# A change to a kernel

A Trainium2 kernel in raw Bass. Each change is traced through the code before it is run; then its result is given, and at the end why.

## The inputs

From the reference program:

~~~python
D_MODEL = 1024
BATCH = 1
SEQ = 512
DEPTH = 1
D_RNN = 1536
LRU_HEADS = 16
LRU_HEAD_DIM = D_RNN // LRU_HEADS
CONV_WIDTH = 4
LRU_C = 8.0
D_S5 = D_MODEL
S5_GROUP = 16
S5_GROUPS = D_S5 // S5_GROUP
S5_STATE = 64
S5_CHUNK = 128
SPLITS = (D_RNN, 2 * D_RNN, 2 * D_RNN + D_S5, 2 * D_RNN + D_S5 + D_MODEL)
D_IN = 2 * D_RNN + D_S5 + 2 * D_MODEL
N_EXPERTS = 64
TOP_K = 8
N_EXPERT_GROUPS = 8
TOPK_GROUPS = 4
D_EXPERT = 256
ROUTED_SCALE = 2.5
EXPERT_CHUNK = 8
D_PLE = 256
LN_EPS = 1e-5
ALPHA = (2 * DEPTH) ** 0.25
BETA = (8 * DEPTH) ** -0.25
kernel_name = 'hybrid_rglru_s5_moe_deepnorm'
~~~

The reference program's inputs, by name, type and shape:

~~~text
x: float32 [1, 512, 1024]
p: float32 [1, 1, 512, 256]
w_in: float32 [1, 1024, 6144]
conv_w: float32 [1, 4, 1536]
conv_b: float32 [1, 1536]
lru_wa: float32 [1, 16, 96, 96]
lru_ba: float32 [1, 16, 96]
lru_wx: float32 [1, 16, 96, 96]
lru_bx: float32 [1, 16, 96]
lru_lambda: float32 [1, 1536]
w_lru_out: float32 [1, 1536, 1024]
s5_a_re: float32 [1, 64, 64]
s5_a_im: float32 [1, 64, 64]
s5_b_re: float32 [1, 64, 64, 16]
s5_b_im: float32 [1, 64, 64, 16]
s5_c_re: float32 [1, 64, 16, 64]
s5_c_im: float32 [1, 64, 16, 64]
s5_d: float32 [1, 1024]
s5_log_dt: float32 [1, 64]
w_glu: float32 [1, 1024, 2048]
b_glu: float32 [1, 2048]
w_out: float32 [1, 1024, 1024]
ln1_g: float32 [1, 1024]
ln1_b: float32 [1, 1024]
router_w: float32 [1, 1024, 64]
router_bias: float32 [1, 64]
moe_w_gate: float32 [1, 64, 1024, 256]
moe_w_up: float32 [1, 64, 1024, 256]
moe_w_down: float32 [1, 64, 256, 1024]
shared_w_gate: float32 [1, 1024, 256]
shared_w_up: float32 [1, 1024, 256]
shared_w_down: float32 [1, 256, 1024]
ple_w: float32 [1, 256, 1024]
ple_gate_w: float32 [1, 1024, 1024]
ple_gate_b: float32 [1, 1024]
ln2_g: float32 [1, 1024]
ln2_b: float32 [1, 1024]
~~~

## The kernel

This version passes the check below. Parts that the changes do not touch are left out, as marked.

~~~python
import concourse.bass as bass
from concourse import mybir
from contextlib import ExitStack
import math
P = 128
T = 512
TT = T // P
D = 1024
KD = D // P
D_RNN = 1536
MR = D_RNN // P
NB = 4
ML = MR // NB
CB = ML * P
HD = 96
# ... lines 16 to 19 left out
NC = T // L
# ... lines 21 to 33 left out
OV = (T * K - E) // SL
NT = E + OV
LEVELS = (T - 1) // SL
NOROW = 2 * T
# ... lines 38 to 50 left out
def decoder_layer(nc, A, out):
# ... lines 52 to 59 left out
    with ctx:
        COLS = 53200
        arena = ctx.enter_context(nc.sbuf_tensor("arena", [P, COLS], f32))
        arena_at = nc.sbuf_base - 4 * COLS
        banks = [ctx.enter_context(nc.psum_tensor(f"bank{i}", [P, 512], f32)) for i in range(8)]
        def dram(name, shape, dt=f32):
            return nc.dram_tensor(name, shape, dt, kind="Internal").ap()
        u_dram = dram("u_dram", (T, D))
        k_dram = dram("k_dram", (NB, GB, GP, (2 * L - 1) * GP))
        x1_dram = dram("x1_dram", (T, D))
        acc_dram = dram("acc_dram", (T, D))
        def sem(name):
            return ctx.enter_context(nc.semaphore(name))
        top = [0]
        def at(off, cols, rows_=P):
            assert off + cols <= COLS, (off, cols)
            return arena[0:rows_, off:off + cols]
        def new(cols, rows_=P):
            off = top[0]
            top[0] += cols
            return at(off, cols, rows_)
        def part(name, off, n, width):
            assert off % 8 == 0 and off + n * width <= COLS
            t = nc.alloc_sbuf_tensor_at(name, (P, n * width), f32r, offset=arena_at + 4 * off)
            return t[:, :].rearrange("p (k t) -> p k t", k=n)
# ... lines 85 to 88 left out
        def tile_parts(name, offs):
            return [part(f"{name}{k}", o, 1, T)[:, 0] for k, o in enumerate(offs)]
        ident = new(P)
        ones = new(P)
        strict = new(P)
        chan = new(112)
        c_lru = new(2 * MR)
        lnt = new(8 * MR)
        eps_t = new(8)
        x_off = top[0]
        xT = new(KD * T).rearrange("p (k t) -> p k t", k=KD)
        late = top[0]
        xH = tile_parts("x_high", [late + k * T for k in range(KD)])
        xL = tile_parts("x_low", [x_off + k * T for k in range(KD)])
        new(KD * T)
        ylru_off = top[0]
        ylru = new(MR * T).rearrange("p (m t) -> p m t", m=MR)
        ys_off = top[0]
        ysT = new(KD * T).rearrange("p (m t) -> p m t", m=KD)
        mid = top[0]
        wa_at = [mid + m * 2 * KD * P for m in range(ML)]
        new(ML * 2 * KD * P)
# ... lines 111 to 120 stand in the diff
        bT = new(2 * GP * NQ).rearrange("p (c q j) -> p c q j", c=2, j=GP)
        cT = new(2 * GP * NQ).rearrange("p (c q j) -> p c q j", c=2, j=GP)
        pw = new((L + 1) * 2 * NQ).rearrange("p (j c q) -> p j c q", j=L + 1, c=2)
        misc = new(5 * NQ).rearrange("p (v q) -> p v q", v=5)
        dT = new(G, GP)
        dI = new(GB * GP, GP).rearrange("p (g j) -> p g j", g=GB)
        qc_off = top[0]
        Q = new(2 * QB * (L + 1) * GP).rearrange("p (c q j o) -> p c q j o", c=2, q=QB, j=L + 1)
        r_off = top[0]
        R = new(2 * QB * P).rearrange("p (c q x) -> p c q x", c=2, q=QB)
        uy_off = top[0]
        U2 = at(uy_off, L * GB * GP, NC).rearrange("p (l x) -> p l x", l=L)
        Y2 = U2
        new(L * GB * GP)
        Kp = at(r_off, GB * (2 * L - 1) * GP, GP).rearrange("p (g x) -> p g x", g=GB)
        rt_off = top[0]
# ... lines 137 to 142 stand in the diff
        new(2 * QB * NC + 4 * QB - 4 * NQ)
        Et = at(ys_off, NB * 2 * QB * NC).rearrange("p (b c q n) -> p b c q n", b=NB, c=2, q=QB)
        hp_off = top[0]
        hp = new(2 * QB * (NC + 1)).rearrange("p (c q n) -> p c q n", c=2, q=QB)
        mag = new(QB * NC).rearrange("p (q n) -> p q n", q=QB)
        tq = QB * (L + 1) * GP
        tmp_off = top[0]
        new(2 * tq)
        tA = at(tmp_off, tq)
        tB = at(tmp_off + tq, tq)
        t5 = [at(tmp_off + n * QB * NC, QB * NC).rearrange("p (q n) -> p q n", q=QB) for n in range(4)]
        te4 = [at(ylru_off + (ML + 2 * n) * T, NQ * NC // 2).rearrange("p (b q n) -> p b q n", b=NB, q=QB) for n in range(4)]
        wu = at(ylru_off, KD * D).rearrange("p (k c) -> p k c", k=KD)
        xtok0 = at(r_off, TT * D).rearrange("p (t d) -> p t d", t=TT)
        usb = at(rt_off, TT * D).rearrange("p (t d) -> p t d", t=TT)
        braw = at(lru_off, 2 * NS * 2 * GP, NQ).rearrange("p (c x j) -> p c x j", c=2, j=GP)
        craw = [at(o, GP * P, NQ).rearrange("p (j x) -> p j x", j=GP) for o in (lru_off + 4096, ylru_off + 8192)]
        rows = at(tmp_off, P, 112)
# ... lines 161 to 169 left out
        b0 = late + (MR + KD) * T
        b1 = b0 + WB
        m_off = b0 + 2 * WB
        merged = at(m_off, KD * T).rearrange("p (m t) -> p m t", m=KD)
        sg_off = m_off + KD * T
        sg = [[at(sg_off + (5 * n + j) * T, T) for j in range(5)] for n in range(2)]
        tail = sg_off + 10 * T
        wb_at = [mid, mid + PB, tail, tail + PB]
        wb = [at(o, MR * P).rearrange("p (k c) -> p k c", k=MR) for o in wb_at]
        wb_lo = [part(f"wb_low{n}", o, MR, P) for n, o in enumerate(wb_at)]
        wb_hi = [part(f"wb_high{n}", o + MR * P, MR, P) for n, o in enumerate(wb_at)]
        lH_off = mid + 2 * PB
        lH = tile_parts("lru_high", [lH_off + k * T for k in range(MR)])
        lL = tile_parts("lru_low", [ylru_off + k * T for k in range(MR)])
        yH = tile_parts("s5_high", [s5_off + k * T for k in range(KD - 1)] + [lH_off + MR * T])
        yL = tile_parts("s5_low", [ys_off + k * T for k in range(KD)])
        x1 = at(tail, TT * D).rearrange("p (t d) -> p t d", t=TT)
        x1T = at(late + 4096, KD * T).rearrange("p (k t) -> p k t", k=KD)
# ... lines 188 to 191 left out
        pT = at(b1 + 9216, 2 * T).rearrange("p (k t) -> p k t", k=2)
# ... lines 193 to 197 left out
        gu_raw = [plain(f"gate_up{n}", o, 2 * KD, F) for n, o in enumerate(gu_at)]
# ... lines 199 to 201 left out
        dn = [plain(f"down{n}", o, 2, D) for n, o in enumerate(dn_at)]
# ... lines 203 to 206 left out
        xe_hi = part("rows_high", tail + 4096, KD, SL)
        xe_lo = part("rows_low", tail + 4096 + KD * SL, KD, SL)
        gu_hi = [part(f"gate_up_high{n}", o, 2, w)[:, :, 0:KD * F].rearrange("p w (k f) -> p w k f", k=KD)
                 for n, (o, w) in enumerate(((x_off, KD * F), (b1 + 8192, sg_off - b1 - 8192)))]
        gu_lo = [part(f"gate_up_low{n}", o, 2 * KD, F) for n, o in enumerate(gu_at)]
        heT = [at(b1 + 10240 + 512 * n, SL) for n in range(2)]
        heT_hi = [part(f"hidden_high{n}", b1 + 10336 + 512 * n, 1, SL)[:, 0] for n in range(2)]
        heT_lo = [part(f"hidden_low{n}", b1 + 10432 + 512 * n, 1, SL)[:, 0] for n in range(2)]
        dn_hi = [part(f"down_high{n}", o, 1, D)[:, 0] for n, o in enumerate((sg_off + 4 * D, m_off))]
        dn_lo = [part(f"down_low{n}", o, 1, D)[:, 0] for n, o in enumerate(dn_at)]
# ... lines 217 to 244 left out
        texcol = sc(2719, 1)
        tilef = sc(2720, TT * K).rearrange("p (t k) -> p t k", t=TT)
        inf_ = sc(2752, TT * K).rearrange("p (t k) -> p t k", t=TT)
        place, sixteens = (sc(1744 + 64 * n, 2 * TT * K).rearrange("p (v t k) -> p v t k", v=2, t=TT) for n in range(2))
        slotD = sc(400, 2 * SL, NT)
        idxT = sc(2800, NT, SL)
        gateT = sc(2906, NT, SL)
        idxcol = sc(3012, 5, SL)
        eqt = at(b0 + 6144, TT * K * E).rearrange("p (t k e) -> p t k e", t=TT, k=K)
        eqp = at(x_off, TT * K * E).rearrange("p (t k e) -> p t k e", t=TT, k=K)
        pair = at(x_off + 2048, TT * EG * EG).rearrange("p (t a b) -> p t a b", t=TT, a=EG)
        pair2 = at(x_off + 2304, TT * EG * EG).rearrange("p (t a b) -> p t a b", t=TT, a=EG)
        in_tile = [at(x_off + t * K * NT, K * NT).rearrange("p (k n) -> p k n", k=K) for t in range(TT)]
        at_slot = [at(o, 2 * K * SL).rearrange("p (v k s) -> p v k s", v=2, k=K)
                   for o in (late, late + 2 * K * SL, sg_off, b0 + 6144)]
        s_x = [sem(f"x_tile_loaded{t}") for t in range(TT)]
        names = """ple_val wu2_loaded scaled last_ready rows_added col_seen sc_col  acc_stored slot_col  U2_turned b_val  rows_loaded s5_loaded bc_loaded wu_loaded const_ready xT_put xT_act xT_dve rows_put rows_kept
            bc_put bc_kept u_put u_kept u_stored dar_ready polar_ready
# ... lines 263 to 269 stand in the diff
            x1T_put x1T_kept pT_put pT_kept router_put score_ready mask_ready rows_zeroed
            picks_ready table_put table_kept tokT_put idx_ready ple_put pg_biased pg_sig ple_done
            sh_put sh_silu sh_hid sh_hT_put sh_hT sh_y_put sh_done texp_ready
            xT_e_put xT_e_high xT_e_low g_e_put silu_e hid_e hT_e_put hT_e_kept y_e_put y_e_act y_e_dve
             hT_e_high dn_e_high dn_e_low
             gu_e_high gu_e_low
             o_w         o_y_kept o_put o_act o_dve
            over_done out_ready out_stored""".split()
        S = {n: sem(n) for n in names}
        s_w = [sem(f"weights_loaded{n}") for n in range(4)]
        s_wgu = [sem(f"expert_in{u}") for u in range(4)]
        s_wdn = [sem(f"expert_down{u}") for u in range(4)]
        s_gath = [sem(f"rows_gathered{u}") for u in range(4)]
        def need(eng, name, v):
            if v > 0:
                eng.wait_ge(S[name], v)
        def wait(eng, s, v):
            if not isinstance(v, int) or v > 0:
                eng.wait_ge(s, v)
        block = ctx.enter_context(nc.Block())
        def bc(ap, axis, n):
            shape = list(ap.shape)
            shape.insert(axis, n)
            return ap.unsqueeze(axis).to_broadcast(shape)
        w_in, w_glu, w_lo, w_out = A["w_in"][0], A["w_glu"][0], A["w_lru_out"][0], A["w_out"][0]
        x_tok = A["x"][0].rearrange("(t p) d -> p t d", p=P)
        w_in_k = w_in.rearrange("(p k) c -> p k c", k=KD)
        w_glu_k = w_glu.rearrange("(k p) c -> p k c", p=P)
        w_lo_k = w_lo.rearrange("(k p) c -> p k c", p=P)
        X_COL, G_COL, U_COL, GA_COL, GB_COL = 0, D_RNN, 2 * D_RNN, 2 * D_RNN + D, 2 * D_RNN + 2 * D
        PIECES = []
        for h in range(CB // HD):
            r0 = h * HD
            while r0 < (h + 1) * HD:
# ... lines 304 to 312 stand in the diff
            for t in range(TT):
                sp.dma_start(xtok0[:, t, :], x_tok[:, t, :]).then_inc(s_x[t], 16)
            srcs = [(A["conv_w"][0].rearrange("w (m p) -> (w m) p", p=P), 4 * MR)]
            srcs += [(A[n][0].rearrange("(m p) -> m p", p=P), MR) for n in ("conv_b",)]
            srcs += [(A[n][0].rearrange("h j -> (h j)").rearrange("(m p) -> m p", p=P), MR) for n in ("lru_ba", "lru_bx")]
            srcs += [(A["lru_lambda"][0].rearrange("(m p) -> m p", p=P), MR)]
            srcs += [(A["b_glu"][0].rearrange("(m p) -> m p", p=P), 2 * KD)]
            r0 = 0
            for src, n in srcs:
                sp.dma_start(rows[r0:r0 + n, :], src).then_inc(S["rows_loaded"], 16)
                r0 += n
            sp.dma_start(drow, A["s5_d"][0].rearrange("(g j) -> g j", j=GP)).then_inc(S["rows_loaded"], 16)
            sp.dma_start(p_are, A["s5_a_re"][0].rearrange("(q h) n -> q (h n)", h=2)).then_inc(S["s5_loaded"], 16)
            sp.dma_start(p_aim, A["s5_a_im"][0].rearrange("(q h) n -> q (h n)", h=2)).then_inc(S["s5_loaded"], 16)
            sp.dma_start(ldt[:, 0:2], A["s5_log_dt"][0].rearrange("(q h) -> q h", h=2)).then_inc(S["s5_loaded"], 16)
            sp.dma_start(wu[:, :, 0:512], w_in_k[:, :, U_COL:U_COL + 512]).then_inc(S["wu_loaded"], 16)
            for c, n in enumerate(("s5_b_re", "s5_b_im")):
                sp.dma_start(braw[:, c].rearrange("p x j -> p (x j)"),
                             A[n][0].rearrange("(q h) n j -> q (h n j)", h=2)).then_inc(S["bc_loaded"], 16)
            for c, n in enumerate(("s5_c_re", "s5_c_im")):
# ... lines 333 to 336 left out
            def load_a(col, b, m):
                c0 = col + b * CB + m * P
                sp.dma_start(wa[m], w_in_k[:, :, c0:c0 + P]).then_inc(s_w[m], 16)
            def load_bd(b):
                for g, n in enumerate(("lru_wa", "lru_wx")):
                    for h, i0, cnt_, t, p0 in PIECES:
                        sp.dma_start(bd[p0:p0 + cnt_, g, t, h * HD:(h + 1) * HD],
                                     A[n][0, b * (CB // HD) + h, i0:i0 + cnt_, :]).then_inc(S["bd_loaded"], 16)
# ... lines 345 to 357 left out
            for b in range(NB):
# ... lines 359 to 365 left out
                sp.dma_start(k_dram[b].rearrange("g j x -> j g x"), Kp).then_inc(S["k_stored"], 16)
                sp.wait_ge(S["k_stored"], 16 * (b + 1))
                need(sp, "Y_put", 2 * b)
# ... lines 369 to 372 left out
                if b + 1 < NB:
# ... lines 374 to 376 left out
                    sp.wait_ge(S["gates_put"], 2 * ML * (b + 1))
# ... lines 378 to 380 left out
            B_SRC = ((w_in_k, GA_COL), (w_in_k, GB_COL), (w_glu_k, D), (w_glu_k, 0))
            for n in range(5 * KD):
                m, w = divmod(n, 5)
# ... lines 384 to 390 left out
                if w < 4:
                    src, c0 = B_SRC[w]
                    sp.dma_start(wb[n % 4][:, 0:KD], src[:, :, c0 + P * m:c0 + P * (m + 1)]).then_inc(s_w[n % 4], 16)
# ... lines 394 to 402 left out
            for v, n in enumerate(("ln1_g", "ln1_b", "ln2_g", "ln2_b", "ple_gate_b")):
# ... lines 404 to 408 left out
            for w, n in enumerate(("shared_w_gate", "shared_w_up")):
# ... lines 410 to 417 left out
            def load_in(e, u, done):
                for w, src in enumerate((w_gate_e, w_up_e)):
# ... lines 420 to 468 left out
        def _(pool):
# ... lines 470 to 480 left out
            nc.gpsimd.memset(bd.rearrange("p g k c -> p (g k c)"), 0.0).then_inc(S["bd_zeroed"], 1)
            def low_part(w, lo, hi, n):
                pool.wait_ge(S["w_high"], n + 1)
                nc.gpsimd.tensor_tensor(lo, w, hi.bitcast(f32), ALU.subtract).then_inc(S["w_split"], 1)
            def low_b(n):
                nk = MR if n % 5 == 4 else KD
                low_part(wb[n % 4][:, 0:nk], wb_lo[n % 4][:, 0:nk], wb_hi[n % 4][:, 0:nk], 2 * MR + n)
            for m in range(ML):
                low_part(wa[m], wa_lo[m], wa_hi[m], m)
            for b in range(NB):
                low_part(wa[0], wa_lo[0], wa_hi[0], ML * (2 * b + 1))
                pool.wait_ge(S["u2_loaded"], 16 * (b + 1))
                if b == 0:
                    pool.wait_ge(S["u_stored"], 16)
                need(pool, "Y_put", 2 * b)
                nc.gpsimd.tensor_copy(U2g.rearrange("c g (l o) -> c l g o", l=L),
                                      U2.rearrange("c l (g o) -> c l g o", g=GB)).then_inc(S["U2_turned"], 1)
                for m in range(1, ML):
                    low_part(wa[m], wa_lo[m], wa_hi[m], ML * (2 * b + 1) + m)
                pool.wait_ge(S["RT_put"], 4 * (b + 1))
                pool.wait_ge(S["U_put"], 2 * (b + 1))
                need(pool, "K_ready", b)
                nc.gpsimd.memset(Kp[:, :, 0:(L - 1) * GP], 0.0)
# ... lines 504 to 509 stand in the diff
                    low_b(0)
                for m in range(ML):
                    pool.wait_ge(S["decay_ready"], ML * b + m + 1)
                    nc.gpsimd.tensor_tensor(ii[:, m], ii[:, m], xc[:, m], ALU.mult).then_inc(S["ix_ready"], 1)
                    pool.drain()
                    nc.gpsimd.tensor_tensor(xc[:, m], aa[:, m], aa[:, m], ALU.mult).then_inc(S["square_ready"], 1)
                if b + 1 < NB:
                    for m in range(1, ML):
                        low_part(wa[m], wa_lo[m], wa_hi[m], ML * (2 * b + 2) + m)
            for n in range(1, 5 * KD):
                low_b(n)
            pool.wait_ge(S["b_val"], 5 * KD)
            nc.gpsimd.memset(ones_e, 1.0)
            nc.gpsimd.iota(iota_e, [[1, E]], base=0, channel_multiplier=0, allow_small_or_imprecise_dtypes=True)
            nc.gpsimd.iota(e128, [[SL, E]], base=0, channel_multiplier=0, allow_small_or_imprecise_dtypes=True)
            nc.gpsimd.iota(iota_s, [[1, NDMA], [NDMA, SL // NDMA]], base=0, channel_multiplier=0,
                           allow_small_or_imprecise_dtypes=True)
# ... lines 527 to 537 left out
            def gather(e, u, n):
# ... lines 539 to 541 left out
                nc.gpsimd.indirect_dma_start(
                    out=xg[u], out_offset=None, in_=x1_dram,
                    in_offset=bass.IndirectOffsetOnAxis(ap=idxcol[:, u:u + 1].bitcast(u32), axis=0),
                    bounds_check=T - 1, oob_is_err=False).then_inc(s_gath[u], 16)
            def add_rows(buf, e, n):
# ... lines 547 to 551 left out
                nc.gpsimd.indirect_dma_start(
                    out=acc_dram, out_offset=bass.IndirectOffsetOnAxis(ap=idxcol[:, 4:5].bitcast(u32), axis=0),
                    in_=yb[buf], in_offset=None, bounds_check=T - 1, oob_is_err=False,
# ... lines 555 to 593 left out
        mm = nc.tensor.matmul
        def mm3(dst, w_hi, w_lo, v_hi, v_lo, start, stop):
            mm(dst, w_hi, v_hi, start=start, stop=False)
            mm(dst, w_hi, v_lo, start=False, stop=False)
            return mm(dst, w_lo, v_hi, start=False, stop=stop)
        @block.tensor
        def _(pe):
# ... lines 601 to 617 left out
            def u_proj(n):
                hf, t = divmod(n, TT)
# ... lines 620 to 624 left out
                for k in range(KD):
                    last = mm(banks[(5 + n) % 8][:, :], xT[:, k, t * P:(t + 1) * P], wu[:, k, hf * 512:(hf + 1) * 512],
# ... lines 627 to 643 left out
            for n, v in enumerate((8, 10, 7, 3, 2)):
# ... lines 645 to 655 left out
            def b_product(v):
                m, j = divmod(v, 5)
                pe.wait_ge(S["w_split"], 2 * MR + v + 1)
                if v == 0:
                    pe.wait_ge(S["gates_kept"], 6 * NB)
                if v == 2:
                    pe.wait_ge(S["yT_kept"], 2 * NB)
                if v >= 8:
                    pm, pj = divmod(v - 8, 5)
# ... lines 665 to 668 left out
                hi, lo = wb_hi[v % 4], wb_lo[v % 4]
                nk = MR if j == 4 else KD
                for k in range(nk):
# ... lines 672 to 674 left out
                    last = mm3(banks[v % 8][:, :], hi[:, k], lo[:, k], vh, vl, k == 0, k == nk - 1)
# ... lines 676 to 680 left out
            for b in range(NB):
                for m in range(1, ML):
                    x_proj(b, m)
                def g_proj(m):
                    if m:
                        pe.wait_ge(S["conv_done"], ML * b + m)
# ... lines 687 to 692 left out
                pe.wait_ge(S["U2_turned"], b + 1)
                if b == 0:
                    pe.wait_ge(S["powers_kept"], 1)
                need(pe, "yT_kept", 2 * b)
# ... lines 697 to 702 left out
                need(pe, "Y_kept", 4 * b)
                for n in range(2 * QB):
                    q, c = divmod(n, 2)
# ... lines 706 to 709 left out
                pe.wait_ge(S["RT_kept"], 4 * (b + 1))
                for q in range(QB):
                    for c in range(2):
                        for h in range(2):
                            hs = slice(h * NS, (h + 1) * NS)
                            last = mm(banks[4 + 2 * h + q // 4][0:GP, (q % 4) * P:(q % 4 + 1) * P],
                                      bT[hs, c, b * QB + q, :], Q[hs, c, q, 0:L, :], start=(c == 0), stop=(c == 1))
                    if q % 4 == 3:
                        last.then_inc(S["K_put"], 1)
                g_proj(1)
                pe.wait_ge(S["K_ready"], b + 1)
                for c in range(2):
                    for q in range(QB):
                        for h in range(2):
                            last = mm(banks[4 + c][h * NS:(h + 1) * NS, q * NC:(q + 1) * NC],
                                      RT[:, q, c, h * NS:(h + 1) * NS], U[:, 2 * q + h, :], start=True, stop=True)
                last.then_inc(S["S_put"], 1)
# ... lines 727 to 743 stand in the diff
                    for h in range(2):
                        mm(y_bank(h, q), U[:, 2 * q + h, :], M[:, 2 * q + h, :], start=(q % 4 == 0), stop=False)
                for j in range(2):
                    for c in range(2):
                        for q in range(4 * j, 4 * j + 4):
                            for h in range(2):
                                hs = slice(h * NS, (h + 1) * NS)
                                last = mm(y_bank(h, q), hp[hs, c, q, 0:NC], Q[hs, c, q, 1:L + 1, :],
                                          start=False, stop=(c == 1 and q % 4 == 3))
                    last.then_inc(S["Y_put"], 1)
                if b + 1 < NB:
                    pe.wait_ge(S["gates_kept"], 6 * (b + 1))
                    x_proj(b + 1, 0)
                else:
                    b_product(0)
                pe.wait_ge(S["Y_kept"], 4 * (b + 1))
                for s in range(2):
# ... lines 761 to 783 left out
            for n in range(2 * TT):
                t, hf = divmod(n, 2)
                if n >= 4:
                    pe.wait_ge(S["res_added"], n - 3)
                for k in range(KD):
                    if n == 0 and k == KD - 1:
                        pe.wait_ge(S["b_done"], KD)
                    last = mm(banks[n % 4][:, :], merged[:, k, t * P:(t + 1) * P], wout[:, k, hf * 512:(hf + 1) * 512],
# ... lines 792 to 797 left out
            def ple_gate(t):
                for hf in range(2):
# ... lines 800 to 803 left out
                    for k in range(KD):
                        last = mm(banks[hf][:, :], x1T[:, k, t * P:(t + 1) * P], pleg[:, k, hf * 512:(hf + 1) * 512],
                                  start=(k == 0), stop=(k == KD - 1))
                    last.then_inc(S["ple_put"], 1)
            def ple_value(t):
# ... lines 809 to 813 left out
                for hf in range(2):
                    for k in range(2):
                        last = mm(banks[2 + hf][:, :], pT[:, k, t * P:(t + 1) * P], plew[:, k, hf * 512:(hf + 1) * 512],
# ... lines 817 to 819 left out
            def sh_in(t):
                for k in range(KD):
                    last = mm(banks[SH_BANKS[t]][:, :], x1T[:, k, t * P:(t + 1) * P], gu[3][:, k, :, :],
                              start=(k == 0), stop=(k == KD - 1))
                last.then_inc(S["sh_put"], 1)
            def route(t):
                pe.wait_ge(S["pT_kept"], 2)
                pe.wait_ge(S["x1T_kept"], 2 * t + 2)
                for k in range(KD):
                    last = mm(banks[6][:, t * E:(t + 1) * E], x1T[:, k, t * P:(t + 1) * P], wrt[:, k, :],
                              start=(k == 0), stop=(k == KD - 1))
                return last
            def ranks():
                pe.wait_ge(S["mask_ready"], 1)
                for t in range(TT):
                    for s in range(t + 1):
                        mm(banks[7][:, t * E:(t + 1) * E], strict if s == t else ones, mask[:, s, :], start=(s == 0), stop=(s == t))
                for s in range(TT):
                    last = mm(banks[7][:, TT * E:(TT + 1) * E], ones, mask[:, s, :], start=(s == 0), stop=(s == TT - 1))
                last.then_inc(S["router_put"], 1)
            def slot_table():
                for t in range(TT):
                    pe.wait_ge(S["picks_ready"], t + 1)
                    for k in range(K):
                        last = mm(banks[6][0:NT, 0:2 * SL], in_tile[t][:, k, :], at_slot[t][:, :, k, :],
                                  start=(t == 0 and k == 0), stop=(t == TT - 1 and k == K - 1))
                mm(banks[7][0:1, 400:448], texcol, ident[:, 0:48], start=True, stop=True).then_inc(S["table_put"], 1)
# ... lines 847 to 874 left out
            def sh_turn(t):
                pe.wait_ge(S["sh_hid"], t + 1)
                need(pe, "sh_hT", t - 1)
# ... lines 878 to 881 left out
            def sh_out(t):
# ... lines 883 to 885 left out
                for hf in range(2):
                    need(pe, "sh_done", 2 * (t - 1) + hf + 1)
                    for k in range(2):
                        last = mm(banks[6 + hf][:, :], hT[t % 2][:, k, :], dn[3][:, k, hf * 512:(hf + 1) * 512],
# ... lines 890 to 914 left out
            def down(i, u):
# ... lines 916 to 920 left out
                for hf in range(2):
                    hs = slice(hf * 512, (hf + 1) * 512)
                    mm3(banks[5 + hf][0:SL, :], heT_hi[u % 2], heT_lo[u % 2], dn_hi[u % 2][:, hs], dn_lo[u % 4][:, hs], True, False)
                    last = mm(banks[5 + hf][0:SL, :], heT[u % 2], dn[u % 4][:, 1, hs], start=False, stop=True)
# ... lines 925 to 955 left out
            with pe.If(n_over > 0):
                with pe.Fori(0, OV) as i:
                    with pe.If(i < n_over):
# ... lines 959 to 966 left out
                        for k in range(KD):
                            last = mm(banks[2][0:SL, :], xgT[:, k, :], gu[0][:, k, :, :], start=(k == 0), stop=(k == KD - 1))
# ... lines 969 to 975 left out
                        for hf in range(2):
                            for k in range(2):
                                last = mm(banks[5 + hf][0:SL, :], ohT[:, k, 0:SL], dn[0][:, k, hf * 512:(hf + 1) * 512],
# ... lines 979 to 982 left out
        def _(act):
            def f(out_, in_, func, **kw):
                return nc.scalar.activation(out_, in_, func, **kw)
            for t in range(TT):
                act.wait_ge(S["xT_put"], 2 * t + 1)
                f(xT[:, 0:4, t * P:(t + 1) * P], banks[2 * t][:, :].rearrange("p (k x) -> p k x", k=4),
                  ACT.Copy).then_inc(S["xT_act"], 1)
# ... lines 990 to 999 left out
            for c in (1, 3):
                act.wait_ge(S["bc_put"], c + 1)
                f((bT if c < 2 else cT)[:, 1].rearrange("p q j -> p j q"), banks[1 + c][:, :].rearrange("p (j q) -> p j q", j=GP),
                  ACT.Copy).then_inc(S["bc_kept"], 1)
            def high_a(m, n):
                act.wait_ge(s_w[m], 16 * (n + 1))
                f(wa_hi[m], wa[m], ACT.Copy).then_inc(S["w_high"], 1)
            def high_b(n):
# ... lines 1008 to 1010 left out
                f(wb_hi[n % 4][:, 0:nk], wb[n % 4][:, 0:nk], ACT.Copy).then_inc(S["w_high"], 1)
# ... lines 1012 to 1014 left out
            for k in range(KD):
                f(xH[k], xT[:, k], ACT.Copy).then_inc(S["high_ready"], 1)
            for n in range(2 * TT):
                hf, t = divmod(n, TT)
                act.wait_ge(S["u_put"], n + 1)
                f(usb[:, t, hf * 512:(hf + 1) * 512], banks[(5 + n) % 8][:, :], ACT.Copy).then_inc(S["u_kept"], 1)
            act.wait_ge(S["lru_c_ready"], 1)
            for b in range(NB):
                for m in range(ML):
                    if m == (2 if b == 0 else 0):
                        high_a(0, 2 * b + 1)
                    ch = ML * b + m
                    act.wait_ge(S["xproj_put"], ML * b + m + 1)
                    need(act, "lru_done", ML * b)
                    f(xc[:, m, :], banks[m][:, :], ACT.Identity, scale=chan[:, 3 * MR + ch:3 * MR + ch + 1],
                      bias=chan[:, 4 * MR + ch:4 * MR + ch + 1]).then_inc(S["conv_begun"], 1)
                for s in range(2):
                    act.wait_ge(S["U_put"], 2 * b + s + 1)
                    f(U[:, 8 * s:8 * s + 8, :].rearrange("p g c -> p (g c)"), banks[4 + s][:, :], ACT.Copy).then_inc(S["U_kept"], 1)
                if b == 0:
                    act.wait_ge(S["u_stored"], 16)
                for j in range(4):
                    act.wait_ge(S["RT_put"], 4 * b + j + 1)
                    f(RT[:, 2 * j:2 * j + 2].rearrange("p q c x -> p (q c x)"), banks[4 + j][:, :], ACT.Copy).then_inc(S["RT_kept"], 1)
                high_a(1, 2 * b + 1)
                high_a(2, 2 * b + 1)
                for m in range(ML):
                    act.wait_ge(S["gproj_put"], ML * b + m + 1)
                    f(ylru[:, ML * b + m, :], banks[G_BANKS[m]][:, :], ACT.Gelu_apprx_tanh).then_inc(S["g_kept"], 1)
                    for n in range(4 if m == 0 else 0):
                        j, h = divmod(n, 2)
# ... lines 1046 to 1058 stand in the diff
                    high_a(1, 2 * b + 2)
                    high_a(2, 2 * b + 2)
                else:
                    high_b(1)
                act.drain()
                for m in range(ML):
                    ch = ML * b + m
                    f(aa[:, m, :], rr[:, m, :], ACT.Exp, scale=c_lru[:, ch:ch + 1])
                    act.drain()
                    f(rr[:, m, :], rr[:, m, :], ACT.Tanh, scale=c_lru[:, MR + ch:MR + ch + 1]).then_inc(S["decay_ready"], 1)
                act.wait_ge(S["k_stored"], 16 * (b + 1))
                for n in range(4):
                    j, h = divmod(n, 2)
                    act.wait_ge(S["Y_put"], 2 * b + j + 1)
                    f(Y2.rearrange("c l (j q h o) -> c j h q l o", j=2, q=4, h=2)[:, j, h],
                      banks[4 + 2 * h + j][0:NC, :].rearrange("c (q l o) -> c q l o", q=4, l=L),
                      ACT.Gelu_apprx_tanh).then_inc(S["Y_kept"], 1)
                for m in range(ML):
                    act.wait_ge(S["mult2_ready"], ML * b + m + 1)
                    f(rr[:, m, :], rr[:, m, :], ACT.Sqrt).then_inc(S["mult_ready"], 1)
                for s in range(2):
                    act.wait_ge(S["yT_put"], 2 * b + s + 1)
                    f(ysT[:, 2 * b + s, :].rearrange("p (c l) -> p l c", l=L),
                      banks[4 + s][:, :].rearrange("p (l c) -> p l c", l=L), ACT.Copy).then_inc(S["yT_kept"], 1)
            act.drain()
            for k in range(KD):
                if k == KD - 1:
                    act.wait_ge(S["lru_done"], MR)
                f(yH[k], ysT[:, k], ACT.Copy).then_inc(S["high_ready"], 1)
# ... lines 1088 to 1090 left out
            for k in range(MR):
                f(lH[k], ylru[:, k], ACT.Copy).then_inc(S["high_ready"], 1)
                if k == 3:
                    high_b(4)
            for n in range(5 * KD):
                m, j = divmod(n, 5)
                if j == 0:
                    need(act, "b_done", m - 1)
                if j < 3:
                    act.wait_ge(S["b_val"], n + 1)
                    kw = {"bias": chan[:, 8 * MR + KD + m:8 * MR + KD + m + 1]} if j == 2 else {}
                    f(sg[m % 2][j], banks[n % 8][:, :], ACT.Sigmoid, **kw).then_inc(S["b_sig"], 1)
                if 0 < n < 5 * KD - 4:
                    high_b(n + 4)
            def x1_kept(t, halves):
                act.wait_ge(S["x1T_put"], t + 1)
                for h in halves:
                    f(x1T[:, 4 * h:4 * h + 4, t * P:(t + 1) * P], banks[4 + h][:, :].rearrange("p (k x) -> p k x", k=4),
                      ACT.Copy).then_inc(S["x1T_kept"], 1)
            for t in range(TT):
                act.wait_ge(S["var_ready"], t + 1)
                f(stats[:, 4 * t + 2:4 * t + 3], stats[:, 4 * t + 1:4 * t + 2], ACT.Sqrt, bias=eps_t[:, 0:1]).then_inc(S["std_ready"], 1)
                if t == 2:
                    act.wait_ge(S["pT_put"], 1)
                    for c in range(2):
                        f(pT[:, c, :], banks[6 + c][:, :], ACT.Copy).then_inc(S["pT_kept"], 1)
# ... lines 1117 to 1120 left out
            f(score.rearrange("p t e -> p (t e)"), banks[6][:, 0:TT * E], ACT.Sigmoid).then_inc(S["score_ready"], 1)
            for t in range(TT):
                act.wait_ge(S["pg_biased"], 2 * t + 2)
                f(tmpd[t % 2], tmpd[t % 2], ACT.Sigmoid).then_inc(S["pg_sig"], 1)
            def rows_high(i, u):
                act.wait_ge(S["xT_e_put"], 4 * i + u + 1)
                for h in range(2):
                    f(xe_hi[:, 4 * h:4 * h + 4], banks[h][:, 0:4 * SL].rearrange("p (k x) -> p k x", k=4),
                      ACT.Copy).then_inc(S["xT_e_high"], 1)
            def gate_up_high(i, u):
                act.wait_ge(s_wgu[u % 4], 32 * i + 32 * (u // 4 + 1))
                wait(act, S["g_e_put"], 4 * i + u - 1)
                for k in range(2):
                    for w in range(2):
                        ks = slice(KD * w + 4 * k, KD * w + 4 * k + 4)
                        f(gu_hi[u % 2][:, w, 4 * k:4 * k + 4], gu_raw[u % 4][:, ks], ACT.Copy).then_inc(S["gu_e_high"], 1)
            def down_high(i, u):
# ... lines 1138 to 1141 left out
                f(dn_hi[u % 2], dn[u % 4][:, 0], ACT.Copy).then_inc(S["dn_e_high"], 1)
            def hid_high(i, u):
                act.wait_ge(S["hT_e_put"], 4 * i + u + 1)
                f(heT_hi[u % 2], banks[4][:, 0:SL], ACT.Copy).then_inc(S["hT_e_high"], 1)
            def y_kept(i, u):
                wait(act, S["rows_added"], 64 * i + 16 * (u - 1))
                act.wait_ge(S["y_e_put"], 4 * i + u + 1)
                f(yb[u % 2][:, 0:512], banks[5][0:SL, :], ACT.Copy).then_inc(S["y_e_act"], 1)
# ... lines 1150 to 1161 left out
            def sh_silu(t):
                act.wait_ge(S["sh_put"], t + 1)
                need(act, "sh_hid", t - 1)
# ... lines 1165 to 1183 left out
            with act.If(n_over > 0):
                with act.Fori(0, OV) as i:
                    with act.If(i < n_over):
                        act.wait_ge(S["o_put"], 4 * i + 1)
                        f(xgT[:, 0:4, :], banks[0][:, 0:4 * SL].rearrange("p (k x) -> p k x", k=4), ACT.Copy).then_inc(S["o_act"], 1)
# ... lines 1189 to 1191 left out
            for t in range(TT):
                act.wait_ge(S["var_ready"], TT + t + 1)
                f(stats[:, 4 * t + 2:4 * t + 3], stats[:, 4 * t + 1:4 * t + 2], ACT.Sqrt, bias=eps_t[:, 0:1]).then_inc(S["std_ready"], 1)
        @block.vector
        def _(dve):
# ... lines 1197 to 1232 left out
            V_.tensor_copy(chan, banks[0][:, 0:112])
            V_.tensor_copy(dT, banks[0][0:GP, P:P + G])
            d()
            lam = chan[:, 7 * MR:8 * MR]
# ... lines 1237 to 1284 left out
            tt(sm[:, 10, :], sm[:, 10, :], sm[:, 11, :], ALU.subtract)
# ... lines 1286 to 1288 left out
            for _ in range(3):
# ... lines 1290 to 1293 left out
                tt(cos, sm[:, 0, :], sm[:, 1, :], ALU.subtract)
                ts(sin, sm[:, 4, :], 2.0, None, ALU.mult)
                d()
            for n in (1, 2, 4):
# ... lines 1298 to 1301 left out
                for c, (f0, f1, op) in enumerate(((cr, ci, ALU.subtract), (ci, cr, ALU.add))):
# ... lines 1303 to 1308 left out
            def low(dst, v, hi, n):
                dve.wait_ge(S["high_ready"], n + 1)
                tt(dst, v, hi.bitcast(f32), ALU.subtract).then_inc(S["low_ready"], 1)
# ... lines 1312 to 1325 left out
            tt(bT[:, 0], w[0], w[1], ALU.subtract)
            tt(bT[:, 1], w[2], w[3], ALU.add)
            d()
            def tables_in(b):
                qs = slice(b * QB, (b + 1) * QB)
                need(dve, "k_stored", 16 * b)
# ... lines 1332 to 1337 left out
                for c, (c0, c1, op) in enumerate(((0, 1, ALU.subtract), (1, 0, ALU.add))):
                    tt(x8, bb[0], pv[c0], ALU.mult)
# ... lines 1340 to 1344 left out
            def tables_out(b):
                qs = slice(b * QB, (b + 1) * QB)
                x, y = (tm.rearrange("p (q j o) -> p q j o", q=QB, j=L + 1) for tm in (tA, tB))
                need(dve, "Y_put", 2 * b)
                cc = [bc(cT[:, c, qs, :], 2, L + 1) for c in range(2)]
                pv = [bc(pw[:, 0:L + 1, k, qs].rearrange("p j q -> p q j"), 3, GP) for k in range(2)]
                for c in range(2):
# ... lines 1352 to 1354 left out
                    if c == 0:
                        tt(Q[:, 0], x, y, ALU.subtract)
                    else:
                        stt(Q[:, 1].rearrange("p q j o -> p (q j o)"), tA, -1.0, tB, ALU.mult, ALU.subtract)
                    d()
                dve.sem_inc(S["Q_ready"], 1)
            def turns():
# ... lines 1362 to 1367 left out
                while n < NC:
# ... lines 1369 to 1378 left out
                    tt(Et[:, :, 0, :, n:2 * n], a0, a1, ALU.subtract)
                    tt(Et[:, :, 1, :, n:2 * n], a2, a3, ALU.add)
                    if 2 * n < NC:
# ... lines 1382 to 1384 left out
                        tt(V[:, 0], V[:, 0], V[:, 3], ALU.subtract)
# ... lines 1386 to 1399 left out
            for b in range(NB):
                for m in range(ML):
                    ch = ML * b + m
                    dve.wait_ge(S["conv_begun"], ch + 1)
                    for s in range(1, 4):
                        wc = (3 - s) * MR + ch
                        ins = stt(xc[:, m, s:], banks[m][:, 0:T - s], chan[:, wc:wc + 1], xc[:, m, s:], ALU.mult, ALU.add)
                        if s < 3:
                            d()
                    ins.then_inc(S["conv_done"], 1)
# ... lines 1410 to 1412 left out
                dve.wait_ge(S["S_put"], b + 1)
# ... lines 1414 to 1422 left out
                tt(a2, a2, a3, ALU.subtract)
# ... lines 1424 to 1428 left out
                hr, hi = hp[:, 0, :, 1:NC + 1], hp[:, 1, :, 1:NC + 1]
# ... lines 1430 to 1432 left out
                tt(hr, a0, a2, ALU.subtract)
# ... lines 1434 to 1437 left out
                tt(hi, a0, a2, ALU.add).then_inc(S["h_ready"], 1)
# ... lines 1439 to 1441 left out
                for m in range(ML):
                    ch = ML * b + m
                    dve.wait_ge(S["square_ready"], ch + 1)
                    stt(rr[:, m], xc[:, m], 1.0, rr[:, m], ALU.add, ALU.mult).then_inc(S["mult2_ready"], 1)
                for m in range(ML):
                    ch = ML * b + m
                    dve.wait_ge(S["mult_ready"], ch + 1)
                    dve.wait_ge(S["ix_ready"], ch + 1)
                    V_.memset(rr[:, m, 0:1], 1.0)
                    d()
                    tt(ii[:, m], ii[:, m], rr[:, m], ALU.mult)
                    d()
                    V_.tensor_tensor_scan(rr[:, m], aa[:, m], ii[:, m], 0.0, ALU.mult, ALU.add)
                    d()
                    dve.wait_ge(S["g_kept"], ch + 1)
                    tt(ylru[:, ch], ylru[:, ch], rr[:, m], ALU.mult).then_inc(S["lru_done"], 1)
# ... lines 1458 to 1465 left out
            for m in range(KD):
# ... lines 1467 to 1469 left out
                stt(s[3], banks[(5 * m + 3) % 8][:, :], chan[:, 8 * MR + m:8 * MR + m + 1], s[2], ALU.add, ALU.mult)
# ... lines 1471 to 1482 left out
            def scale(v, t, gb, n):
# ... lines 1484 to 1486 left out
                ts(v, v, stats[:, 4 * t:4 * t + 1], stats[:, 4 * t + 3:4 * t + 4], ALU.subtract, ALU.mult)
# ... lines 1488 to 1504 left out
            V_.tensor_copy(x1T[:, 4:8, (TT - 1) * P:T], banks[5][:, :].rearrange("p (k x) -> p k x", k=4)).then_inc(S["x1T_kept"], 1)
# ... lines 1506 to 1598 left out
            tt(cbase, ovi, ovc, ALU.subtract)
# ... lines 1600 to 1604 left out
            tt(cbase, cbase, e128, ALU.subtract)
# ... lines 1606 to 1659 left out
            def sh_hid(t):
                dve.wait_ge(S["sh_silu"], t + 1)
                need(dve, "sh_hT_put", t - 1)
# ... lines 1663 to 1672 left out
            def rows_low(i, u):
                for h in range(2):
                    ks = slice(4 * h, 4 * h + 4)
                    dve.wait_ge(S["xT_e_high"], 8 * i + 2 * u + h + 1)
                    tt(xe_lo[:, ks], banks[h][:, 0:4 * SL].rearrange("p (k x) -> p k x", k=4), xe_hi[:, ks].bitcast(f32),
                       ALU.subtract).then_inc(S["xT_e_low"], 1)
            def gate_up_low(i, u):
                for k in range(2):
                    for w in range(2):
                        ks = slice(KD * w + 4 * k, KD * w + 4 * k + 4)
                        dve.wait_ge(S["gu_e_high"], 16 * i + 4 * u + 2 * k + w + 1)
                        tt(gu_lo[u % 4][:, ks], gu_raw[u % 4][:, ks], gu_hi[u % 2][:, w, 4 * k:4 * k + 4].bitcast(f32),
                           ALU.subtract).then_inc(S["gu_e_low"], 1)
# ... lines 1686 to 1689 left out
            def expert(i, u, more=True):
# ... lines 1691 to 1698 left out
                tt(dn_lo[u % 4], dn[u % 4][:, 0], dn_hi[u % 2].bitcast(f32), ALU.subtract).then_inc(S["dn_e_low"], 1)
# ... lines 1700 to 1704 left out
                tt(heT_lo[u % 2], banks[4][:, 0:SL], heT_hi[u % 2].bitcast(f32), ALU.subtract).then_inc(S["hT_e_kept"], 1)
# ... lines 1706 to 1754 left out
def kernel(**inputs):
# ... lines 1756 to 1764 left out
    out = nc.dram_tensor("out_dram", (1, T, D), mybir.dt.float32, kind="ExternalOutput").ap()
# ... lines 1766 to 1768 left out
~~~

## The check

Each version is built for the chip and then run in the instruction-level simulator with its race detector on. The run must end, and the outputs must be finite and agree with the reference within bounds. A version can fail by a data race, a semaphore race, a deadlock, NaN or inf, wrong values, a read of memory that it has not written, or a refusal by the build. The simulator fills memory that was never written with NaN and refuses most reads of bytes that still belong to an earlier tile.

## Change 1, to the kernel above

~~~diff
--- before.py
+++ after.py
@@ -111,10 +111,13 @@
         wa = [at(o, KD * P).rearrange("p (k c) -> p k c", k=KD) for o in wa_at]
         wa_lo = [part(f"wa_low{n}", o, KD, P) for n, o in enumerate(wa_at)]
         wa_hi = [part(f"wa_high{n}", o + KD * P, KD, P) for n, o in enumerate(wa_at)]
+        bd_off = top[0]
         bd = new(2 * ML * CB).rearrange("p (g k c) -> p g k c", g=2, k=ML)
         lru_off = top[0]
         xc = new(ML * T).rearrange("p (m t) -> p m t", m=ML)
+        rr_off = top[0]
         rr = new(ML * T).rearrange("p (m t) -> p m t", m=ML)
+        ii_off = top[0]
         ii = new(ML * T).rearrange("p (m t) -> p m t", m=ML)
         aa = new(ML * T).rearrange("p (m t) -> p m t", m=ML)
         s5_off = top[0]
@@ -137,6 +140,15 @@
         RT = new(2 * QB * P).rearrange("p (q c x) -> p q c x", q=QB, c=2)
         U2g = at(top[0], GB * P, NC).rearrange("p (g x) -> p g x", g=GB)
         M = new(GB * P).rearrange("p (g x) -> p g x", g=GB)
+        bd_hi_a = part("bd_high_a", uy_off + 1792, 2, P)
+        bd_hi_b = part("bd_high_b", rt_off + ML * T, 4, P)
+        bd_hi = [[bd_hi_a[:, 0], bd_hi_b[:, 0], bd_hi_a[:, 1]], [bd_hi_b[:, 1 + m] for m in range(ML)]]
+        bd_sq = [at(bd_off + g * ML * CB, ML * 512).rearrange("p (k x) -> p k x", k=ML)[:, :, 0:P] for g in range(2)]
+        bd_lo_a = part("bd_low_a", rr_off + T, 2, P)
+        bd_lo_b = part("bd_low_b", ii_off + T, 4, P)
+        bd_lo = [[bd_lo_a[:, 0], bd_lo_b[:, 0], bd_lo_a[:, 1]], [bd_lo_b[:, 1 + m] for m in range(ML)]]
+        xc_hi = tile_parts("conv_high", [rt_off + m * T for m in range(ML)])
+        xc_lo = tile_parts("conv_low", [uy_off + m * T for m in range(ML)])
         u_off = top[0]
         U = new(GB * NC).rearrange("p (g c) -> p g c", g=GB)
         V = new(4 * NQ).rearrange("p (c b q) -> p c b q", c=4, b=NB)
@@ -263,7 +275,7 @@
             powers_ready powers_put powers_kept lru_c_ready
             high_ready low_ready w_high w_split K_kept u2_loaded bd_loaded bd_zeroed U_put U_kept xproj_put conv_begun conv_done
             R_ready RT_put RT_kept gproj_put g_kept Q_ready K_put K_ready k_stored M_loaded S_put h_ready
-            gates_put gates_kept decay_ready square_ready ix_ready mult2_ready mult_ready lru_done
+            bd_high bd_low xc_high xc_low gates_put gates_kept decay_ready square_ready ix_ready mult2_ready mult_ready lru_done
             Y_put Y_kept yT_put yT_kept
             b_sig b_done wout_loaded lnp_loaded pleg_loaded
             ple_loaded shared_loaded res_put res_added var_ready std_ready x1_ready x1_stored
@@ -304,9 +316,9 @@
                 n = min((h + 1) * HD, (r0 // P + 1) * P) - r0
                 PIECES.append((h, r0 - h * HD, n, r0 // P, r0 % P))
                 r0 += n
-        PAIRS = [(k, m) for m in range(ML) for k in range(ML)
-                 if any(t == k and h * HD < (m + 1) * P and (h + 1) * HD > m * P for h, _, _, t, _ in PIECES)]
-        LRU_BANKS = [2, 3, 0, 1, 2, 3]
+        GATES = [(0, 0), (0, 2), (1, 0), (1, 2), (0, 1), (1, 1)]
+        GATE_BANK = {(0, 0): 2, (0, 2): 0, (1, 0): 3, (1, 2): 1, (0, 1): 2, (1, 1): 0}
+        SIDES = {0: (1, 0, 64, 96, 32), 2: (1, 64, 64, 0, 32), 1: (0, 96, 32, 0, 64), 3: (2, 0, 32, 64, 64)}
         G_BANKS = [3, 0, 1]
         @block.sync
         def _(sp):
@@ -504,6 +516,20 @@
                 nc.gpsimd.tensor_tensor(dI, bc(ident[0:GP, 0:GP], 1, GB), bc(dT[:, b * GB:(b + 1) * GB], 2, GP), ALU.mult)
                 pool.drain()
                 pool.sem_inc(S["K_kept"], 1)
+                def conv_low(n, k):
+                    pool.wait_ge(S["xc_high"], ML * b + n + 1)
+                    nc.gpsimd.tensor_tensor(xc_lo[k], xc[:, k], xc_hi[k].bitcast(f32), ALU.subtract).then_inc(S["xc_low"], 1)
+                def square_low(n, w, lo, hi):
+                    pool.wait_ge(S["bd_high"], 3 * b + n + 1)
+                    nc.gpsimd.tensor_tensor(lo, w, hi.bitcast(f32), ALU.subtract).then_inc(S["bd_low"], 1)
+                pool.wait_ge(S["k_stored"], 16 * (b + 1))
+                conv_low(0, 0)
+                conv_low(1, 2)
+                need(pool, "lru_done", ML * b)
+                square_low(0, bd_sq[0][:, 0:ML:2], bd_lo_a, bd_hi_a)
+                conv_low(2, 1)
+                square_low(1, bd_sq[0][:, 1], bd_lo_b[:, 0], bd_hi_b[:, 0])
+                square_low(2, bd_sq[1], bd_lo_b[:, 1:1 + ML], bd_hi_b[:, 1:1 + ML])
                 if b + 1 < NB:
                     low_part(wa[0], wa_lo[0], wa_hi[0], ML * (2 * b + 2))
                 else:
@@ -727,17 +753,41 @@
                 g_proj(2)
                 pe.wait_ge(S["bd_loaded"], 16 * 2 * len(PIECES) * (b + 1))
                 pe.wait_ge(S["conv_done"], ML * (b + 1))
-                for n in range(2 * ML):
-                    g, m = divmod(n, ML)
-                    if n in (1, 2, 3):
-                        pe.wait_ge(S["g_kept"], ML * b + n)
-                    if n > 3:
-                        pe.wait_ge(S["gates_kept"], 6 * b + n - 3)
-                    ks = [k for k, mt in PAIRS if mt == m]
-                    for k in ks:
-                        last = mm(banks[LRU_BANKS[n]][:, :], bd[:, g, k, m * P:(m + 1) * P], xc[:, k, :],
-                                  start=(k == ks[0]), stop=(k == ks[-1]))
-                    last.then_inc(S["gates_put"], 1)
+                def gate_square(g, m, part):
+                    w, v = ((bd_hi, xc_hi), (bd_hi, xc_lo), (bd_lo, xc_hi))[part]
+                    return mm(banks[GATE_BANK[g, m]][:, :], w[g][m], v[m], start=(part == 0), stop=(part == 2))
+                def gate_side(g, m, side):
+                    k, r0, nr, c0, ncol = SIDES[side]
+                    mm(banks[GATE_BANK[g, m]][c0:c0 + ncol, :],
+                       bd[r0:r0 + nr, g, k, m * P + c0:m * P + c0 + ncol], xc[r0:r0 + nr, k, :],
+                       start=False, stop=False)
+                for g in range(2):
+                    if g == 0:
+                        pe.wait_ge(S["g_kept"], ML * b + 2)
+                    else:
+                        pe.wait_ge(S["g_kept"], ML * b + 3)
+                    for m in (0, 2):
+                        if g == 0:
+                            pe.wait_ge(S["xc_low"], ML * b + (1 if m == 0 else 2))
+                        else:
+                            pe.wait_ge(S["bd_high"], 3 * b + 3)
+                        gate_square(g, m, 0)
+                        gate_square(g, m, 1)
+                    gate_side(g, 0, 0)
+                    gate_side(g, 2, 2)
+                    pe.wait_ge(S["bd_low"], 3 * b + (1 if g == 0 else 3))
+                    for m in (0, 2):
+                        gate_square(g, m, 2).then_inc(S["gates_put"], 1)
+                pe.wait_ge(S["gates_kept"], 6 * b + 2)
+                pe.wait_ge(S["xc_low"], ML * (b + 1))
+                for g in range(2):
+                    gate_square(g, 1, 0)
+                    gate_square(g, 1, 1)
+                for g in range(2):
+                    gate_side(g, 1, 1)
+                    gate_side(g, 1, 3)
+                for g in range(2):
+                    gate_square(g, 1, 2).then_inc(S["gates_put"], 1)
                 pe.wait_ge(S["h_ready"], b + 1)
                 pe.wait_ge(S["M_loaded"], 16 * L * (b + 1))
                 for q in range(QB):
@@ -1046,13 +1096,22 @@
                         act.wait_ge(S["K_put"], 2 * b + j + 1)
                         f(Kp.rearrange("p (j q h) x -> p j q h x", q=4, h=2)[:, j, :, h, (L - 1) * GP:],
                           banks[4 + 2 * h + j][0:GP, :].rearrange("p (q x) -> p q x", q=4), ACT.Copy).then_inc(S["K_kept"], 1)
+                    if m == 1:
+                        act.wait_ge(S["bd_loaded"], 16 * 2 * len(PIECES) * (b + 1))
+                        act.wait_ge(S["U2_turned"], b + 1)
+                        f(bd_hi_a, bd_sq[0][:, 0:ML:2], ACT.Copy).then_inc(S["bd_high"], 1)
+                        act.wait_ge(S["conv_done"], ML * (b + 1))
+                        act.wait_ge(S["S_put"], b + 1)
+                        for k in (0, 2, 1):
+                            f(xc_hi[k], xc[:, k], ACT.Copy).then_inc(S["xc_high"], 1)
+                        f(bd_hi_b[:, 0], bd_sq[0][:, 1], ACT.Copy).then_inc(S["bd_high"], 1)
+                        f(bd_hi_b[:, 1:1 + ML], bd_sq[1], ACT.Copy).then_inc(S["bd_high"], 1)
                 if b + 1 < NB:
                     high_a(0, 2 * b + 2)
-                for n in range(2 * ML):
-                    g, m = divmod(n, ML)
+                for n, (g, m) in enumerate(GATES):
                     ch = (5 + g) * MR + ML * b + m
                     act.wait_ge(S["gates_put"], 6 * b + n + 1)
-                    f((rr, ii)[g][:, m, :], banks[LRU_BANKS[n]][:, :], ACT.Sigmoid, bias=chan[:, ch:ch + 1]).then_inc(S["gates_kept"], 1)
+                    f((rr, ii)[g][:, m, :], banks[GATE_BANK[g, m]][:, :], ACT.Sigmoid, bias=chan[:, ch:ch + 1]).then_inc(S["gates_kept"], 1)
                     if n == 3 and b + 1 == NB:
                         high_b(0)
                 if b + 1 < NB:
~~~

### Trace

1. Hunks in order.
 - Layout 1: names `bd_off`, `rr_off`, `ii_off`; no space is added.
 - Layout 2: aliases `bd_hi_a/b`, `bd_sq`, `bd_lo_a/b`, `xc_hi`, `xc_lo` in the U2/Kp, RT, rr and ii bytes.
 - Semaphores: `bd_high bd_low xc_high xc_low`.
 - Tables: `PAIRS` and `LRU_BANKS` give way to `GATES`, `GATE_BANK`, `SIDES`.
 - Pool: `conv_low` three times and `square_low` three times per block, after a `k_stored` wait.
 - PE: each gate becomes a three-product square plus fp32 side strips, in banks 2, 0, 3, 1, 2, 0.
 - ACT: high parts are made at `m == 1`; the gate evacuation order is `GATES`.

2. Do the diagonal squares and strips cover the block matrix? CB is 384 with heads of 96. Head 1 (rows 96-191) crosses tile 0/1 and head 2 (192-287) crosses 1/2. The off-diagonal pieces are: rows 128-191 to columns 96-127, rows 96-127 to columns 128-191, rows 192-255 to columns 256-287, rows 256-287 to columns 192-255. In `SIDES` form these are (1,0,64,96,32), (0,96,32,0,64), (1,64,64,0,32), (2,0,32,64,64). All four match, and the calls `(g,0,0)`, `(g,2,2)`, `(g,1,1)`, `(g,1,3)` pair them with the right m.

3. `bd_sq[g]`: the diagonal square k starts at 384k + 128k = 512k, so the view with pitch 512 and slice 0:128 is right. For g=1 the last square ends at 1152+1024+128 = 2304, the end of `bd`; the overhang is never accessed. `bd_hi[0]` is a0, b0, a1, and `0:ML:2` fills a with squares 0 and 2; `bd_hi_b[:,1:4]` takes g=1. The low lists agree. Operand shapes are [P,2,128], [P,128], [P,3,128] on both sides.

4. Bytes. `P = L*GP` by the shapes of Kp and M gives L=8, GP=16, NC=64, GB=16, QB=8. R has 2048 columns, and Kp 16*15*16 = 3840, so Kp covers `uy_off` to `uy_off+1792`. `bd_hi_a` takes 1792-2048, just past Kp; `xc_lo` takes 0-1536, inside Kp. `xc_hi` takes RT 0-1536 and `bd_hi_b` 1536-2048, exactly RT's end. `bd_lo_a` lies in rr[:,1] and `bd_lo_b` fills ii[:,1]. The visible column sizes are multiples of 8, so `part` accepts the offsets.

5. Is a live byte overwritten in Kp or U2? `bd_hi_a` waits for `U2_turned` b+1, the one printed read of U2. `xc_lo` is written after `k_stored` 16(b+1), which follows Kp's last reader. Later Y2 writes wait for `Y_put`, and those matmuls stand after all gate matmuls on PE, whose matmuls complete in program order, as the Trainium skill states under PSUM. The next Kp memset waits for `RT_put` 4(b+2), also after them.

6. RT: ACT writes `xc_hi` and `bd_hi_b` after `act.wait_ge(S["S_put"], b + 1)`, the increment on the last matmul reading RT. The next RT write waits for a later `RT_put`. At b=0 `usb` has been stored, since ACT waited for `u_stored` before its first RT copy.

7. rr and ii: do the low parts collide with block b-1, or with this block's sigmoids? Pool waits for `lru_done` 3b before `square_low`. At b=0 the old user is `braw`; ACT passed `bc_put` 4 before `xc_high`, which Pool has met. Sigmoids 1-4 write m=0 and m=2 only. Number 5 writes rr[:,1], after the PE uses of `bd_lo_a`; number 6 writes ii[:,1] after the last PE use of `bd_lo_b`. That is why m=1 comes last.

8. Banks. x projections use 0, 1, 2 and gelu inputs 3, 0, 1. g=0 needs banks 2 and 0: `conv_done` 3(b+1) and `g_kept` 3b+2. g=1 needs 3 and 1: `g_kept` 3b+3. The last pair reuses 2 and 0 after `gates_kept` 6b+2, the sigmoids of (0,0) and (0,2). The put order equals `GATES`. Each part 0 starts its bank over all 128 partitions, so the side strips accumulate onto set bits and part 2 closes the group. Six increments per block still match SP's `gates_put` 6(b+1).

9. Side operands: row starts 0, 64, 96, 0 with 64, 64, 32, 32 rows; outputs start at 96, 0, 0, 64. These are 32-aligned, as the Trainium skill's TensorE page asks. Sides 1 and 3 of one gate use rows 96-127 and 0-31 in the same bank, so could they collide as different row tiles? Their outputs are partitions 0-63 and 64-127, different quadrants. AWS's sentence names the bank, while the skill's PSUM measurement puts the error on bank and quadrant. A small doubt remains.

10. Waits on the parts. ACT makes `bd_hi_a`, then `xc_hi` 0, 2, 1, then the two `bd_hi_b` parts. Pool's `conv_low(0,0)`, `(1,2)`, `(2,1)` follow the same order. PE at g=0 waits for `xc_low` 3b+1 and 3b+2, `bd_low` 3b+1 for `bd_lo_a`; at g=1 for `bd_high` and `bd_low` 3b+3; then `xc_low` 3b+3. For b=0, 1 and 3 the counts are 3, 6 and 12 at block end.

11. At g=0 PE reads `bd_hi_a` without a `bd_high` wait. Is it ordered? The chain is ACT `bd_hi_a`, ACT `xc_hi[0]`, Pool, `xc_low`, PE. No drain stands between the two activations. ACT is strict FIFO and updates fire on completion; nowhere does the Trainium skill state completion order for ACT outright. The two write different bytes, and ACT waits for `conv_done` and `S_put` between them. The chain holds if an ACT completion stands for those before it, which successive counts such as `xc_high` n+1 need as well. This is the thinnest edge.

12. Readers of xc and bd that must end. Pool overwrites xc only after `decay_ready`, which follows all six gates; these need every `xc_low` and contain the sides. SP reloads `bd` after `gates_put` 6(b+1); PE had waited for `bd_high` and `bd_low` 3(b+1), so ACT and Pool readers are included.

13. Deadlock? ACT at m=1 waits for `S_put`, which needs `K_ready`, fed by `K_kept` from ACT at m=0 and from Pool before its new waits. `g_proj(1)` is issued before the `K_ready` wait, so ACT reaches m=1. Pool's `k_stored` needs SP's store, which follows `K_ready`. `xc_high` and all `bd_high` come before ACT's m=2 wait, for which PE issues `g_proj(2)` right after S. Pool's postponed `low_part(wa[0]...)` feeds the next block's projection only. No cycle shows. SP's and DVE's waits are partly left out.

14. Late overlays: `lH` begins at `mid + 2*PB` and may cover bd, xc and rr; ACT writes it after the `lru_done` MR wait, so all gate readers are over. Where `tail` falls against RT, and when SP loads there, is in lines left out.

15. Weighing: index maps, banks, counts and overlays agree. The riskiest new access is PE's read of `bd_hi_a` at g=0, closed by `pe.wait_ge(S["xc_low"], ...)` through ACT order; next are the two row tiles in one bank, and the unseen `tail` loads. A failure would most likely be a data race. The forecast is a pass.

Verdict before the run: it passes the check (chance of passing: 77 in 100).

### Result

The version passed the check. It also gave the right result on a Trainium2 chip.

## Why change 1 passed

A near version read memory that it had not written, or went out of bounds:

~~~text
RuntimeError: Attempt to read data for sbuf tensor arena (id: 6) accessed memory that's potentially conflicting with
  - bd_low0_73 (line 83, 
~~~

From that version to this one:

~~~diff
--- before.py
+++ after.py
@@ -116,5 +116,7 @@
         lru_off = top[0]
         xc = new(ML * T).rearrange("p (m t) -> p m t", m=ML)
+        rr_off = top[0]
         rr = new(ML * T).rearrange("p (m t) -> p m t", m=ML)
+        ii_off = top[0]
         ii = new(ML * T).rearrange("p (m t) -> p m t", m=ML)
         aa = new(ML * T).rearrange("p (m t) -> p m t", m=ML)
@@ -143,6 +145,7 @@
         bd_hi = [[bd_hi_a[:, 0], bd_hi_b[:, 0], bd_hi_a[:, 1]], [bd_hi_b[:, 1 + m] for m in range(ML)]]
         bd_sq = [at(bd_off + g * ML * CB, ML * 512).rearrange("p (k x) -> p k x", k=ML)[:, :, 0:P] for g in range(2)]
-        bd_sq_lo = [part(f"bd_low{g}", bd_off + g * ML * CB, ML, 512)[:, :, 0:P] for g in range(2)]
-        bd_lo = [[bd_sq_lo[g][:, m] for m in range(ML)] for g in range(2)]
+        bd_lo_a = part("bd_low_a", rr_off + T, 2, P)
+        bd_lo_b = part("bd_low_b", ii_off + T, 4, P)
+        bd_lo = [[bd_lo_a[:, 0], bd_lo_b[:, 0], bd_lo_a[:, 1]], [bd_lo_b[:, 1 + m] for m in range(ML)]]
         xc_hi = tile_parts("conv_high", [rt_off + m * T for m in range(ML)])
         xc_lo = tile_parts("conv_low", [uy_off + m * T for m in range(ML)])
@@ -523,8 +526,9 @@
                 conv_low(0, 0)
                 conv_low(1, 2)
-                square_low(0, bd_sq[0][:, 0:ML:2], bd_sq_lo[0][:, 0:ML:2], bd_hi_a)
+                need(pool, "lru_done", ML * b)
+                square_low(0, bd_sq[0][:, 0:ML:2], bd_lo_a, bd_hi_a)
                 conv_low(2, 1)
-                square_low(1, bd_sq[0][:, 1], bd_sq_lo[0][:, 1], bd_hi_b[:, 0])
-                square_low(2, bd_sq[1], bd_sq_lo[1], bd_hi_b[:, 1:1 + ML])
+                square_low(1, bd_sq[0][:, 1], bd_lo_b[:, 0], bd_hi_b[:, 0])
+                square_low(2, bd_sq[1], bd_lo_b[:, 1:1 + ML], bd_hi_b[:, 1:1 + ML])
                 if b + 1 < NB:
                     low_part(wa[0], wa_lo[0], wa_hi[0], ML * (2 * b + 2))
~~~

The easiest place to break is where the gate weights' low parts land. PE's `gate_side` and ACT's `bd_sq` reads go through views of `arena`, while every low part is a separately named `f32r` tensor over arena bytes.

The near version put `bd_low0` and `bd_low1` on top of `bd`, so `square_low` wrote inside bytes that arena reads still needed. Its message reports an arena read that may conflict with `bd_low0_73`. The reader is not named: perhaps a later block's `bd_sq[0]` read, in the columns that `square_low` writes, of zeros that `load_bd` never rewrites. The deciding rule comes from the check and the message: the simulator refuses most reads of bytes that still belong to another tensor.

Here `bd_lo_a = part("bd_low_a", rr_off + T, 2, P)` and `bd_lo_b` take `rr[:, 1]` and `ii[:, 1]`, so `bd` keeps its own bytes. `need(pool, "lru_done", ML * b)` frees them from the previous block. The sigmoids of `(0, 1)` and `(1, 1)`, last in `GATES`, rewrite all 512 columns of each before any arena read, after PE's last use of the low parts.

The trace in hindsight. The forecast was right. One slip is found: step 1 lists `bd_sq` among the aliases in U2/Kp, RT, rr and ii bytes, though it is a view of `bd`'s own bytes, as step 3 has it. Step 7 decided it: low parts in `rr[:, 1]` and `ii[:, 1]`, freed by `lru_done`, rewritten by the fifth and sixth sigmoids. Recounted: `bd_lo_a` has 256 columns, `bd_lo_b` 512, each inside one 512-column tile; Kp runs 3840 - 2048 = 1792 columns past `uy_off`. The trace treated this as ordering only and never asked which named tensor owns the bytes at each arena read, the near version's fault. The pass removes step 11's doubt in the simulator. For step 9's two row tiles in one bank, the reported right chip result shows no harm there. Step 14 rested on left-out lines.

To carry over. When split parts are stored through a second named tensor over existing bytes, list every later read through the old name of the bytes that the second name writes, never-reloaded zeros included, and check that the old name rewrites those bytes first.
